# A change to a kernel

A Trainium2 kernel in raw Bass. Each change is traced through the code before it is run; then its result is given, and at the end why.

## The inputs

From the reference program:

~~~python
D_MODEL = 1024
BATCH = 1
SEQ = 128
DEPTH = 1
DEC_BATCH = 1
DEC_SEQ = 512
PAST_LEN = 128
GRID_W = 64
N_DIFF_HEADS = 4
DIFF_HEAD_DIM = 64
ATT_WIDTH = N_DIFF_HEADS * 2 * DIFF_HEAD_DIM
N_FOURIER_GROUPS = 4
FOURIER_GROUP_DIM = 128
FOURIER_WIDTH = N_FOURIER_GROUPS * FOURIER_GROUP_DIM
MIX_WIDTH = ATT_WIDTH + FOURIER_WIDTH
IN_WIDTH = 3 * ATT_WIDTH + FOURIER_WIDTH
ROPE_BASE = 10000.0
Q_BLOCK = 128
N_PEER_HEADS = 8
PEER_KEY_DIM = 256
N_KEYS = 128
N_EXPERTS = N_KEYS * N_KEYS
PEER_TOPK = 16
TOKEN_BLOCK = 128
EPS = 1e-6
kernel_name = "hybrid_diffattn_fnet_peer_dit_step"
_drawn_inputs = setup_inputs
def setup_inputs(seed: int = 0) -> dict:
    key = jax.random.key(seed)
    ks = jax.random.split(key, 24)
    f32 = jnp.float32
    nrm = lambda k, shp, sc: jax.random.normal(k, shp, f32) * sc
    D = D_MODEL
    cshape = (DEC_BATCH, DEPTH, PAST_LEN, N_DIFF_HEADS, 2 * DIFF_HEAD_DIM)
    return {
        "x_prompt": nrm(ks[0], (BATCH, SEQ, D), 1.0),
        "x_sample": nrm(ks[1], (DEC_BATCH, DEC_SEQ, D), 1.0),
        "cache_k": nrm(ks[2], cshape, 1.0),
        "cache_v": nrm(ks[3], cshape, 1.0),
        "c": nrm(ks[4], (DEC_BATCH, D), 1.0),
        "c_ctx": nrm(ks[5], (D,), 1.0),
        "w_mod": nrm(ks[6], (DEPTH, D, 6 * D), D ** -0.5),
        "b_mod": nrm(ks[7], (DEPTH, 6 * D), 0.01),
        "norm1_g": 1.0 + nrm(ks[8], (DEPTH, D), 0.05),
        "w_in": nrm(ks[9], (DEPTH, D, IN_WIDTH), D ** -0.5),
        "lam_q1": nrm(ks[10], (DEPTH, DIFF_HEAD_DIM), 0.1),
        "lam_k1": nrm(ks[11], (DEPTH, DIFF_HEAD_DIM), 0.1),
        "lam_q2": nrm(ks[12], (DEPTH, DIFF_HEAD_DIM), 0.1),
        "lam_k2": nrm(ks[13], (DEPTH, DIFF_HEAD_DIM), 0.1),
        "subln_g": 1.0 + nrm(ks[14], (DEPTH, 2 * DIFF_HEAD_DIM), 0.05),
        "w_fourier": nrm(ks[15], (DEPTH, N_FOURIER_GROUPS, FOURIER_GROUP_DIM, FOURIER_GROUP_DIM), FOURIER_GROUP_DIM ** -0.5),
        "w_out": nrm(ks[16], (DEPTH, MIX_WIDTH, D), MIX_WIDTH ** -0.5),
        "norm2_g": 1.0 + nrm(ks[17], (DEPTH, D), 0.05),
        "w_query": nrm(ks[18], (DEPTH, D, N_PEER_HEADS * PEER_KEY_DIM), D ** -0.5),
        "sub_keys": nrm(ks[19], (DEPTH, N_PEER_HEADS, 2, N_KEYS, PEER_KEY_DIM // 2), (PEER_KEY_DIM // 2) ** -0.5),
        "expert_u": nrm(ks[20], (DEPTH, N_EXPERTS, D), D ** -0.5),
        "expert_v": nrm(ks[21], (DEPTH, N_EXPERTS, D), 0.5),
        "final_g": 1.0 + nrm(ks[22], (D,), 0.05),
    }
def setup_inputs(seed=0):
    import zlib
    import numpy as np
    out = dict(_drawn_inputs(seed))
    spreads = {}
    factors = {'lam_q1': 5.712}
    for name, (base, spread) in spreads.items():
        noise = np.random.default_rng([zlib.crc32(name.encode()), seed]).standard_normal(out[name].shape)
        drawn = base * np.exp(spread * noise) if base else spread * noise
        out[name] = __import__('jax').numpy.asarray(drawn.astype(out[name].dtype))
    for name, factor in factors.items():
        out[name] = (out[name] * factor).astype(out[name].dtype)
    return out
~~~

## The kernel

This version passes the check below. Parts that the changes do not touch are left out, as marked.

~~~python
import math
from contextlib import ExitStack
import numpy as np
import concourse.bass as bass
from concourse import mybir
ds = bass.ds
P = 128
D = 1024
KD = D // P
NBLK = 5
NSMP = 4
H = 4
DH = 64
NC = 512
HC = NC // 2
MOD_CH = 12
# ... lines 17 to 19 left out
PH = 8
# ... lines 21 to 27 left out
WRING = 3
NB1 = NKEY
NDEN = 3
TD = NDEN * P
PAIRS = NB1 // 2
SPARSE = (4, 0)
RPB = 4
RR = 8
SEG = NB1 // 4
ORDER = (1, 2, 3, 4, 0)
FIN = (4, 0, 1, 2, 3)
QUAD = 4
QUADS = P // QUAD
HALFQ = QUADS // 2
LR, RR1 = 4, 4
# ... lines 43 to 56 stand in the diff
        jobs += [(("fcos",) + u, "act"), (("fsin",) + u, "dve")]
        if i:
            jobs.append((("fmix",) + units[i - 1], "act"))
    jobs.append((("fmix",) + units[-1], "act"))
    return jobs
def _phase2_jobs():
    jobs = []
    for b in range(NBLK):
        jobs += [(("merge", b, half), "dve") for half in range(2)]
    for b in range(NBLK):
        jobs += [(("h2T", b, half), "act") for half in range(2)]
    def query(b, g):
        return [(("query", b, g), "act"), (("score", b, g), "dve")]
    jobs += query(ORDER[0], 0) + query(ORDER[0], 1)
    for n, b in enumerate(ORDER):
        jobs += query(b, 2) + query(b, 3)
        if n + 1 < NBLK:
            jobs += query(ORDER[n + 1], 0) + query(ORDER[n + 1], 1)
    return jobs
class Banks:
    def __init__(self, jobs, nbanks):
        self.pos = {name: n for n, (name, _) in enumerate(jobs)}
        self.who = [w for _, w in jobs]
        self.nbanks = nbanks
        self.total = len(jobs)
    def emptied(self, n):
        return self.who[n], sum(w == self.who[n] for w in self.who[:n + 1])
    def count(self, who):
        return sum(w == who for w in self.who)
def program(nc, xall, condT, w_mod, b_mod, norm1_g, w_in, lam4, subln_g, w_fourier, w_out, norm2_g,
# ... lines 87 to 90 left out
    B1, B2 = Banks(_phase1_jobs(), 8), Banks(_phase2_jobs(), 4)
    ctx = ExitStack()
    with ctx:
        def sb(name, shape, dt=f32):
            return ctx.enter_context(nc.sbuf_tensor(name, shape, dt))
        def sem(name):
            return ctx.enter_context(nc.semaphore(name))
# ... lines 98 to 102 left out
        ss = sb("ss", [P, NBLK])
        rstd = sb("rstd", [P, NBLK])
        amax = sb("amax", [P, 2, 2])
        asum = sb("asum", [P, 2, 2])
        ss4 = sb("ss4", [P, 2, H])
        iota = sb("iota", [P, NKEY])
        places = sb("places", [P, TOPK], bf16)
        idx = sb("idx", [P, 2, SLOTS], u32)
        idxn = sb("idxn", [P, 2, RR], u32)
        gates = sb("gates", [P, 2, SLOTS])
        dots = sb("dots", [P, 2, SLOTS])
        sel = sb("sel", [P, 2, SLOTS])
        gsum = sb("gsum", [P, 2, PH])
# ... lines 116 to 134 stand in the diff
        mixT = cutout(WO + WRING * KD * NC, 5120).rearrange("p (k t) -> p k t", k=KD)
        G2 = cutout(G2O, 2048).rearrange("p (c d) -> p c d", c=2)
        M = cutout(MO, 6144).rearrange("p (c w d) -> p c w d", c=2, w=3)
        SC2, SH2, G1 = range(3)
        h2T = cutout(MO, 5120).rearrange("p (k t) -> p k t", k=KD)
        fing = cutout(MO + 5120, 1024)
        wq7 = cutout(BO + 1024, 2048)
        wq = cutout(CO, 7 * 2048).rearrange("p (k n) -> p k n", k=7)
        keys = cutout(BO + 3072, 2048).rearrange("p (g n) -> p g n", g=16)
        gbuf = cutout(WO, NKEY * P).rearrange("p (i t) -> p i t", i=NKEY)
        lhs1 = [cutout(lo + w * 512, 512).rearrange("p (t n) -> p t n", t=QUAD)
                for lo in (WO + 16384, MO + 5120) for w in range(2)]
        rhs1 = [cutout(CO + 14336 + w * 512, 512).rearrange("p (t n) -> p t n", t=QUAD) for w in range(2)] + [rhs_more[:, :, :],
                cutout(XO + 1280, 512).rearrange("p (t n) -> p t n", t=QUAD)]
        onehot = cutout(XO, 1024).bitcast(bf16).rearrange("p (s j) -> p s j", j=TOPK)
        cand = cutout(XO + 2048, 2 * NCAND).rearrange("p (h n) -> p h n", h=2)
        rest = [cutout(lo, 256).rearrange("p (w n) -> p w n", w=2) for lo in (XO + 2304, XO + 256)]
        cand2 = [cutout(lo, NCAND) for lo in (XO + 2304, XO + 256)]
        idxf = cutout(XO + 2560, 128).bitcast(bf16).rearrange("p (h w j) -> p h w j", h=PH, w=2)
        top = cutout(XO + 2816, 128).rearrange("p (h j) -> p h j", h=PH)
        ranks = cutout(XO + 2688, 128).bitcast(bf16).rearrange("p (w n) -> p w n", w=2)
        far, rowf, colf, lowf = [cutout(XO + lo, 64).bitcast(bf16) for lo in (2944, 3008, 2208, 2432)]
        def flat(t):
            return t[:, :, :].rearrange("p h j -> p (h j)")
        qTq = cutout(XO + 3072, 512).rearrange("p (g t) -> p g t", g=4)
        identb, onesb, downb = [cutout(XO + 1024 + 64 * i, 64).bitcast(bf16) for i in range(3)]
        selT = cutout(XO + 3584, 512).rearrange("p (r w t) -> p r w t", r=2, w=2)
        sel1 = cutout(XO + 4096, 128).bitcast(bf16).rearrange("p (r n) -> p r n", r=2)
        best = cutout(XO + 4352, 256).rearrange("p (h w j) -> p h w j", h=PH, w=2)
        besti = cutout(XO + 4608, 256).bitcast(u32).rearrange("p (h w j) -> p h w j", h=PH, w=2)
        pos = cutout(XO + 4864, 128).bitcast(u32).rearrange("p (h j) -> p h j", h=PH)
        posb = cutout(XO + 4992, 128).bitcast(u32).rearrange("p (h j) -> p h j", h=PH)
        accS = cutout(XO, 2 * D).rearrange("p (s d) -> p s d", s=2)
        H2s = cutout(XO + 2 * D, D)
# ... lines 169 to 176 left out
        hT_hi, hT_lo = sb("hT_hi", [P, KD, TD], f32r), sb("hT_lo", [P, KD, TD], f32r)
        U_hi, U_lo = sb("U_hi", [P, 2, KD, P], f32r), sb("U_lo", [P, 2, KD, P], f32r)
        U_in = sb("U_in", [P, 2, KD, P])
        rows_mid = sb("rows_mid", [P, 2, D])
        rowr = ([cutout(BO + 1024 + r * D, D) for r in range(4)] + [rows_mid[:, r, :] for r in range(2)]
                + [rows_late[:, r, :] for r in range(2)])
        tmp2 = [U_in[:, 0].rearrange("p k n -> p (k n)"), U_in[:, 1].rearrange("p k n -> p (k n)"), V_in[:, 0]]
        creg = cutout(CO, 15360)
        bmod = cutout(CO, 6144, slice(0, 1))
        gbc = creg[:, 6144:8192].rearrange("p (w d) -> p w d", w=2)
        rows = creg[:, 8192:8704].rearrange("p (r n) -> p r n", r=2)
        M1 = creg[:, 9216:13312].rearrange("p (c w d) -> p c w d", c=2, w=2)
        sil = creg[:, 13824:14336].rearrange("p (k c m) -> p k c m", k=KD, c=2)
        cond = creg[:, 14336:14352].rearrange("p (k c) -> p k c", k=KD)
        sig = creg[:, 14352:14368].rearrange("p (k c) -> p k c", k=KD)
        lamv = creg[:, 14368:14624].rearrange("p (w e) -> p w e", w=4)
        kT = creg[:, 0:3072].rearrange("p (h t) -> p h t", h=H)
        qT = creg[:, 3072:5632].rearrange("p (h t) -> p h t", h=H)
        V = creg[:, 5632:8704].rearrange("p (b n) -> p b n", b=6)
        WtT = creg[:, 8704:9984].rearrange("p (r s n) -> p r s n", r=2, s=5)
        ropet = creg[:, 9984:11008].rearrange("p (w n) -> p w n", w=2)
# ... lines 198 to 203 stand in the diff
        wf = creg[:, 14848:15360].rearrange("p (g n) -> p g n", g=4)
        x1_d = nc.dram_tensor("x1_scratch", (NBLK * P, D), f32, kind="Internal").ap()
        gates_d = nc.dram_tensor("gates_scratch", (NB1, P, TD), f32, kind="Internal").ap()
        h2_d = nc.dram_tensor("h2_scratch", (P, D), f32, kind="Internal").ap()
        ps = ctx.enter_context(nc.psum_tensor("ps", [P, 8, NC], f32))
        s_x = sem("s_x"); s_cond = sem("s_cond"); s_const = sem("s_const"); s_bmod = sem("s_bmod")
        s_gbc = sem("s_gbc"); s_kc = sem("s_kc"); s_vc = sem("s_vc"); s_rope = sem("s_rope")
        s_dft = sem("s_dft"); s_wq = sem("s_wq"); s_keys = sem("s_keys"); s_fing = sem("s_fing")
        s_chunk = [sem(f"s_chunk{i}") for i in range(WRING)]
        s_chunk_used = sem("s_chunk_used")
        s_xr = [sem(f"s_xr{b}") for b in range(NBLK)]
# ... lines 215 to 221 stand in the diff
        s_wT = sem("s_wT"); s_wTc = sem("s_wTc"); s_pv = sem("s_pv"); s_praw = sem("s_praw"); s_asq = sem("s_asq"); s_avar = sem("s_avar")
        s_arstd = sem("s_arstd"); s_att = sem("s_att"); s_attT = sem("s_attT"); s_mix = sem("s_mix")
        s_fill2 = sem("s_fill2"); s_act2 = sem("s_act2"); s_dve2 = sem("s_dve2")
        s_x1 = sem("s_x1"); s_sq2 = sem("s_sq2"); s_var2 = sem("s_var2"); s_rstd2 = sem("s_rstd2"); s_h2 = sem("s_h2")
        s_top = sem("s_top"); s_gexp = sem("s_gexp"); s_idx = sem("s_idx"); s_gate = sem("s_gate")
        s_staged = sem("s_staged"); s_ix = sem("s_ix")
        s_spill = sem("s_spill"); s_xf = sem("s_xf"); s_wq7 = sem("s_wq7")
        s_selT = sem("s_selT"); s_selfill = sem("s_selfill"); s_diff = sem("s_diff"); s_dsq = sem("s_dsq"); s_lhs1 = sem("s_lhs1"); s_rhs1 = sem("s_rhs1")
        s_gq = sem("s_gq"); s_gev = sem("s_gev"); s_gout = [sem(f"s_gout{i}") for i in range(2)]
        s_hThi = sem("s_hThi"); s_hTlo = sem("s_hTlo"); s_acc0 = sem("s_acc0")
        s_uin = [sem(f"s_uin{i}") for i in range(2)]
        s_vin = [sem(f"s_vin{i}") for i in range(2)]
        s_gin = [sem(f"s_gin{i}") for i in range(2)]
        s_uhi = sem("s_uhi"); s_ulo = sem("s_ulo"); s_vhi = sem("s_vhi"); s_vlo = sem("s_vlo")
        s_a = sem("s_a"); s_ge = sem("s_ge"); s_c = sem("s_c"); s_chi = sem("s_chi"); s_clo = sem("s_clo")
        s_v = sem("s_v"); s_h2out = sem("s_h2out"); s_h2in = sem("s_h2in")
        s_row = [sem(f"s_row{i}") for i in range(RR)]
        s_used = sem("s_used"); s_gelu = sem("s_gelu"); s_coef = sem("s_coef")
        s_x2 = sem("s_x2"); s_sq3 = sem("s_sq3"); s_var3 = sem("s_var3"); s_rstd3 = sem("s_rstd3"); s_y = sem("s_y")
        s_step = sem("s_step"); s_setp = sem("s_setp")
        DFT_C = MOD_CH + IN_CH
        OUT_C = DFT_C + 1
        CHUNKS = OUT_C + OUT_CH
        IN_ORDER = {"k": 0, "q": 1, "v": 2, "f": 3}
# ... lines 246 to 249 left out
        dftS = chunk[:, DFT_C % WRING].rearrange("p (m s) n -> p m s n", m=2)
        w_query_v = w_query.rearrange("(k p) n -> p k n", p=P)
        UNITS = [(b, h) for b in range(NBLK) for h in range(H)]
        block = ctx.enter_context(nc.Block())
        @block.sync
        def _(sp):
            for i in range(CHUNKS):
                if i == 1:
                    sp.dma_start(X, xall.rearrange("(b p) d -> p b d", p=P)).then_inc(s_x, 16)
                if i >= WRING:
                    sp.wait_ge(s_chunk_used, i - WRING + 1)
                if i < MOD_CH:
                    src = w_mod_v[:, :, i * NC:(i + 1) * NC]
                elif i < DFT_C:
                    c = [IN_COL[x] for x in ("k", "q", "v", "f")][i - MOD_CH]
                    src = w_in_v[:, :, c * NC:(c + 1) * NC]
                elif i == DFT_C:
                    src = dft_seq_d
                else:
                    c = i - OUT_C
                    src = w_out_v[:, :, c * NC:(c + 1) * NC]
                sp.dma_start(chunk[:, i % WRING], src).then_inc(s_chunk[i % WRING], 16)
                if i == DFT_C - 1:
                    sp.wait_ge(s_h1, NBLK)
                    sp.dma_start(dftC, dft_ch_d).then_inc(s_dft, 16)
# ... lines 275 to 297 left out
            for b in range(1, NDEN + 1):
                for half in range(2):
                    sp.wait_ge(s_gev, QUADS * (b - 1) + QUADS // 2 * (half + 1))
                    t0 = half * (P // 2)
                    sp.dma_start(gates_d[:, :, (b - 1) * P + t0:(b - 1) * P + t0 + P // 2].rearrange("i p t -> p i t"),
                                 gbuf[:, :, t0:t0 + P // 2]).then_inc(s_gout[half], 16)
# ... lines 304 to 306 left out
            for half in range(2):
                sp.wait_ge(s_gout[half], 16 * NDEN)
# ... lines 309 to 339 left out
            for n, b in enumerate(FIN):
# ... lines 341 to 344 left out
        def _(pool):
# ... lines 346 to 349 left out
            def spread_mod(j):
                pool.wait_ge(s_rows, j + 1)
                part, half = j // 2, j % 2
                for q in range(4):
                    c = q % 2
                    cols = slice(half * NC + q // 2 * HC, half * NC + (q // 2 + 1) * HC)
                    if part < 2:
                        dst = M1[:, c, 1 - part, cols]
                    else:
                        dst = G2[:, c, cols] if part == 5 else M[:, c, {2: G1, 3: SH2, 4: SC2}[part], cols]
                    pool.partition_broadcast(dst, rows[32 * q:32 * q + 1, j % 2, :], P).then_inc(s_bc, 1)
# ... lines 361 to 366 left out
            for j in range(4, MOD_CH):
                spread_mod(j)
            pool.wait_ge(s_bc, 4 * MOD_CH)
# ... lines 370 to 375 left out
            def stage_rows(k, i, g, count):
                at = (2 * i + g) * RR
                src = idx[:, k, at:at + RR] if isinstance(i, int) else idx[:, k, ds(at, RR)]
                pool.tensor_copy(idxn[:, g, :], src).then_inc(s_ix, 1)
                pool.wait_ge(s_ix, 2 * i + g + count + 1)
                pool.sem_inc(s_staged, 1)
            def fetch(table, i, g, count, row, first):
                if not first and row % 2 == 0:
                    pool.wait_ge(s_used, ((2 * i + g + count) * RR + row) - RR + 2)
# ... lines 385 to 389 left out
            def sixteen(table, k, i, count, first=False):
                for g in range(2):
                    stage_rows(k, i, g, count)
                    for row in range(RR):
                        fetch(table, i, g, count, row, first and g == 0)
            pool.wait_ge(s_idx, 1)
            pool.wait_ge(s_fill2, B2.total)
            for half in range(2):
                pool.wait_ge(s_gout[half], 16 * NDEN)
# ... lines 399 to 402 left out
            for n, (table, k) in enumerate(((expert_u, 1), (expert_v, 0), (expert_v, 1))):
                with pool.Fori(0, SLOTS // 16) as i:
                    sixteen(table, k, i, (n + 1) * SLOTS // RR)
            for n, b in enumerate(FIN):
# ... lines 407 to 409 left out
        def _(act):
# ... lines 411 to 428 left out
            def bank1(*name):
                i = B1.pos[name]
                act.wait_ge(s_fill1, i + 1)
                return ps[:, i % 8, :]
            for j in range(MOD_CH):
                src = bank1("mod", j)
                if j >= 2:
                    act.wait_ge(s_bc, 4 * (j - 1))
                act.copy(rows[:, j % 2, :], src[:, 0:HC]).then_inc(s_rows, 1)
                act.wait_ge(s_rows, j + 1)
                act.nop().then_inc(s_act1, 1)
            def heads_out(name, dst):
                act.activation(dst, bank1(*name).rearrange("p (h t) -> p h t", h=H), ACT.Copy,
                               scale=DH ** -0.5 if name[1] == "q" else 1.0).then_inc(s_act1, 1)
            act.wait_ge(s_mod2, 1)
            act.wait_ge(s_h1, NBLK)
            act.dma_start(ropec[:, 0], cos_d).then_inc(s_rope, 16)
# ... lines 446 to 455 stand in the diff
                        if ci:
                            act.wait_ge(s_fill1, B1.pos[("headT", "k", NBLK - 1)] + 1)
                            act.wait_ge(s_out, 16)
                        act.copy(heads[:, 0, :], bank1("z", c, 0)).then_inc(s_act1, 1)
                        if ci == 0:
                            act.wait_ge(s_act1, B1.emptied(B1.pos[("z", "k", 0)])[1])
                            act.dma_start(state_k, heads[:, 0, :]).then_inc(s_out, 16)
                    else:
# ... lines 464 to 477 stand in the diff
            units = [(s, g) for s in range(2) for g in range(4)]
            def mix_out(u):
                s, g = u
                src = bank1("fmix", s, g)
                if s == 0:
                    act.copy(mixT[:, 4 + g, 0:P], src[:, 0:P]).then_inc(s_act1, 1)
                else:
                    act.copy(mixT[:, 4 + g, P:NBLK * P], src).then_inc(s_act1, 1)
            for i, u in enumerate(units):
                w = NC if u[0] else P
                src = bank1("fcos", *u)
                act.copy(fstage[:, i % 2, 0, 0:w], src[:, 0:w]).then_inc(s_act1, 1)
# ... lines 490 to 494 left out
            def exps(i):
                b, h = UNITS[i]
                for m in range(2):
# ... lines 498 to 502 left out
                    dst = probs[:, i % 2, m, 0:z_ * n_].rearrange("p (z n) -> p z n", n=n_)
                    act.activation(dst, ps[:, 2 * m:2 * m + z_, 0:n_], ACT.Exp, bias=amax[:, i % 2, m:m + 1],
                                   accum_out=asum[:, i % 2, m:m + 1]).then_inc(s_exp, 1)
            def weights_out(i):
# ... lines 507 to 510 left out
                if b == 0:
                    act.copy(WtT[:, i % 2, 0, :], ps[:, 4, 0:P]).then_inc(s_wTc, 1)
                else:
                    act.copy(WtT[:, i % 2, 0:4, :], ps[:, 4, :].rearrange("p (s n) -> p s n", s=4))
                    act.copy(WtT[:, i % 2, 4, :], ps[:, 5, 0:P]).then_inc(s_wTc, 1)
            def att_squares(b):
# ... lines 517 to 519 left out
                act.copy(att, ps[:, 6, :]).then_inc(s_praw, 1)
# ... lines 521 to 525 left out
            def att_out(b):
                act.wait_ge(s_attT, b + 1)
                act.activation(mixT[:, 0:4, b * P:(b + 1) * P], ps[:, 7, :].rearrange("p (h t) -> p h t", h=H),
# ... lines 529 to 543 left out
            def bank2(*name):
                i = B2.pos[name]
                act.wait_ge(s_fill2, i + 1)
                return ps[:, i % 4, :]
            act.wait_ge(s_h2, NBLK)
            for b in range(NBLK):
                for half in range(2):
                    src = bank2("h2T", b, half).rearrange("p (k t) -> p k t", k=4)
                    act.copy(h2T[:, 4 * half:4 * half + 4, b * P:(b + 1) * P], src).then_inc(s_act2, 1)
            def one_hot(q):
# ... lines 554 to 556 left out
                act.activation(lhs1[q % LR], ps[:, 6 + q % 2, :].rearrange("p (t n) -> p t n", t=QUAD),
# ... lines 558 to 560 left out
            def dense_gates(b, p):
                q = (b - 1) * QUADS + p
                act.wait_ge(s_gq, q + 1)
                act.copy(gbuf[:, :, p * QUAD:(p + 1) * QUAD],
                         ps[:, 4 + q % 2, :].rearrange("p (t n) -> p n t", t=QUAD)).then_inc(s_gev, 1)
                if p + LR - 1 < QUADS:
                    one_hot(q + LR - 1)
            def query_out(b, g):
                act.copy(qTq, bank2("query", b, g).rearrange("p (g t) -> p g t", g=4)).then_inc(s_act2, 1)
            def sel_out(b):
                act.wait_ge(s_selfill, b)
                act.copy(selT[:, b % 2], ps[:, 6, 0:2 * P].rearrange("p (w t) -> p w t", w=2)).then_inc(s_selT, 1)
# ... lines 573 to 577 left out
            for n, b in enumerate(ORDER):
# ... lines 579 to 582 left out
                for p in range(QUADS):
                    if p % 8 == 7 and p // 8 < len(ahead):
                        query_out(*ahead[p // 8])
                    if p == HALFQ and n + 1 == NBLK:
                        act.wait_ge(s_fill2, B2.total)
                        act.copy(hT_hi[:, :, :], h2T[:, :, P:P + TD]).then_inc(s_hThi, 1)
# ... lines 589 to 597 left out
            def split_u(n, r, k):
                act.wait_ge(s_uin[r], 16 * k)
                act.copy(U_hi[:, r], U_in[:, r]).then_inc(s_uhi, 1)
            def split_v(n, r, k, first):
# ... lines 602 to 604 left out
                act.copy(V_hi[:, r], V_in[:, r]).then_inc(s_vhi, 1)
            def experts(i, first, last):
                for j in range(2):
# ... lines 608 to 611 left out
                    act.activation(act_t[:, j], ps[:, j, 0:TD], ACT.Gelu).then_inc(s_ge, 1)
# ... lines 613 to 615 left out
                    act.copy(C_hi[:, j], act_t[:, j]).then_inc(s_chi, 1)
# ... lines 617 to 634 left out
            for n, b in enumerate(FIN):
                act.wait_ge(s_x2, n + 1)
                dst = accS[:, SPARSE.index(b)] if b in SPARSE else tmp2[b - 1]
                act.activation(dst, XF[:, b], ACT.Square, accum_out=ss[:, b:b + 1]).then_inc(s_sq3, 1)
        @block.vector
        def _(dve):
# ... lines 641 to 657 left out
            link(dve.tensor_tensor(lam[:, 4:5], lam[:, 3:4], lam[:, 2:3], ALU.subtract))
# ... lines 659 to 673 left out
            dve.wait_ge(s_bc, 4 * MOD_CH)
# ... lines 675 to 678 left out
            def bank1(*name):
                i = B1.pos[name]
                dve.wait_ge(s_fill1, i + 1)
                return ps[:, i % 8, :]
            def rope(c, b, count):
                z = bank1("z", c, b)
                if b >= 2:
                    dve.wait_ge(s_fill1, B1.pos[("headT", c, b - 2)] + 1)
                elif c == "q":
                    dve.wait_ge(s_fill1, B1.pos[("headT", "k", 3)] + 1)
                if count:
                    dve.wait_ge(s_dve1, count)
                out = heads[:, b % 2, :]
                zg = z.rearrange("p (g e) -> p g e", g=8)
                t0 = ropet[:, 0, :].rearrange("p (g e) -> p g e", g=8)
                t1 = ropet[:, 1, :].rearrange("p (g u w e) -> p g u w e", g=8, u=2, w=2)
                zu = z.rearrange("p (g u w e) -> p g u w e", g=8, u=2, w=2)
                cos = ropec[:, 0, b - 1, :].unsqueeze(1).broadcast_to([P, 8, DH])
                sin = ropec[:, 1, b - 1, :].rearrange("p (u w e) -> p u w e", u=2, w=2)
                dve.tensor_tensor(t0, zg, cos, ALU.mult)
                for w in range(2):
                    sw = sin[:, :, w, :].unsqueeze(1).broadcast_to([P, 8, 2, 16])
                    ins = dve.tensor_tensor(t1[:, :, :, w, :], zu[:, :, :, 1 - w, :], sw, ALU.mult)
                steps[0] += 1
# ... lines 703 to 716 stand in the diff
                w = NC if u[0] else P
                src = bank1("fsin", *u)
                if i >= 2:
                    dve.wait_ge(s_fill1, B1.pos[("fmix",) + units[i - 2]] + 1)
                dve.tensor_copy(fstage[:, i % 2, 1, 0:w], src[:, 0:w]).then_inc(s_dve1, 1)
            dve.wait_ge(s_lam, 1)
            def neg_max(i):
                b, h = UNITS[i]
                z_, n_ = (1, P) if b == 0 else (2, KEYS_S // 2)
                for m in range(2):
                    dve.wait_ge(s_scores, 2 * i + m + 1)
                    if i >= 2:
                        dve.wait_ge(s_exp, 2 * (i - 2) + m + 1)
                    dve.tensor_reduce(amax[:, i % 2, m:m + 1], ps[:, 2 * m:2 * m + z_, 0:n_], AX.XY, ALU.max,
# ... lines 731 to 759 left out
            def bank2(*name):
                i = B2.pos[name]
                dve.wait_ge(s_fill2, i + 1)
                return ps[:, i % 4, :]
# ... lines 764 to 771 left out
            for b in range(NBLK):
                c = min(b, 1)
                dve.wait_ge(s_xr[b], 16)
                for half in range(2):
                    cols = slice(half * NC, (half + 1) * NC)
                    src = bank2("merge", b, half)
                    dve.tensor_tensor(H2[b][:, cols], src, M[:, c, G1, cols], ALU.mult).then_inc(s_dve2, 1)
                    dve.wait_ge(s_dve2, B2.emptied(B2.pos[("merge", b, half)])[1])
# ... lines 780 to 788 left out
            def gate_quads(b, count):
                for _ in range(count if b else 0):
                    gate_rows(b, quads[0] % QUADS)
                    quads[0] += 1
            def key_tops(b, g, bd=0, share=(0, 0, 0)):
# ... lines 794 to 797 left out
                for c, (hh, w) in enumerate(chains):
# ... lines 799 to 804 left out
                for c, (hh, w) in enumerate(chains):
# ... lines 806 to 808 left out
                for c, (hh, w) in enumerate(chains):
# ... lines 810 to 814 left out
            def pair_tops(g, bd=0, share=(0, 0, 0)):
                hs = slice(2 * g, 2 * g + 2)
# ... lines 817 to 829 left out
                for hh in range(2):
                    h = 2 * g + hh
                    dve.wait_ge(s_step, done[hh])
                    dve.max_index(pos[:, h, 0:8], top[:, h, 0:8], cand[:, hh, :])
# ... lines 834 to 838 left out
                for hh in range(2):
                    h = 2 * g + hh
                    dve.wait_ge(s_step, done[hh])
                    done[hh] = note(dve.max_index(pos[:, h, 8:16], top[:, h, 8:16], cand2[hh]))
            def select(n, bd=0, share=(0, 0, 0, 0)):
                b = ORDER[n]
                link(dve.tensor_copy(gsum[:, 1, :], top[:, :, 0]))
                dve.tensor_tensor(top[:, :, :], top[:, :, :],
                                  gsum[:, 1, :].unsqueeze(2).broadcast_to([P, PH, TOPK]),
                                  ALU.subtract).then_inc(s_top, 1)
                link(dve.tensor_copy(idxf.rearrange("p h w j -> p (h w j)"), besti[:, :, :, :].rearrange("p h w j -> p (h w j)")))
                dve.tensor_scalar(posb[:, :, :], pos[:, :, :], 3, None, ALU.logical_shift_right)
                link(dve.tensor_scalar(pos[:, :, :], pos[:, :, :], 7, None, ALU.bitwise_and))
                link(dve.scalar_tensor_tensor(out=far, in0=flat(posb), scalar=9.0, in1=flat(pos),
# ... lines 853 to 855 left out
                link(dve.tensor_tensor(lowf, flat(pos), far, ALU.subtract))
# ... lines 857 to 880 left out
            def gate_rows(b, p):
# ... lines 882 to 886 left out
                for t in range(QUAD):
                    at = p * QUAD + t
# ... lines 889 to 904 left out
            for n, b in enumerate(ORDER):
                bd = n if 1 <= n <= NDEN else 0
                ranking(n, b, bd, (1, 2, 1), (0, 1, 1), (2, 2, 2, 3))
                if n + 1 == NBLK:
                    dve.wait_ge(s_hThi, 1)
                    dve.tensor_tensor(hT_lo[:, :, :], h2T[:, :, P:P + TD], hT_hi[:, :, :].bitcast(f32),
                                      ALU.subtract).then_inc(s_hTlo, 1)
                gate_weights(n)
            def split_u(n, r):
                dve.wait_ge(s_uhi, n + 1)
                dve.tensor_tensor(U_lo[:, r], U_in[:, r], U_hi[:, r].bitcast(f32), ALU.subtract).then_inc(s_ulo, 1)
            def split_v(n, r):
                dve.wait_ge(s_vhi, n + 1)
                dve.tensor_tensor(V_lo[:, r], V_in[:, r], V_hi[:, r].bitcast(f32), ALU.subtract).then_inc(s_vlo, 1)
            def experts(i, last, row):
                for j in range(2):
# ... lines 921 to 929 left out
                    dve.tensor_tensor(C_lo[:, j], act_t[:, j], C_hi[:, j].bitcast(f32), ALU.subtract).then_inc(s_clo, 1)
# ... lines 931 to 934 left out
            def dot_row(k):
                def go(i, q):
# ... lines 937 to 939 left out
                    at = (i - 16 * k) * 8 + q
                    dst = dots[:, k, at:at + 1] if isinstance(at, int) else dots[:, k, ds(at, 1)]
                    dve.scalar_tensor_tensor(out=rowr[q], in0=rowr[q], scalar=1.0, in1=h2row[k],
                                             op0=ALU.mult, op1=ALU.mult, accum_out=dst).then_inc(s_used, 1)
                return go
            def add_row(k):
                def go(i, q):
                    dve.wait_ge(s_row[q], 16 * (i + 1))
                    dve.wait_ge(s_used, i * 8 + q)
                    at = (i - 32 - 16 * k) * 8 + q
                    c = dots[:, k, at:at + 1] if isinstance(at, int) else dots[:, k, ds(at, 1)]
# ... lines 951 to 957 left out
            def residual(n):
# ... lines 959 to 966 left out
                else:
                    dve.wait_ge(s_v, NB1)
                    a = tmp2[b - 1]
                    link(dve.tensor_tensor(a.rearrange("p (h d) -> p h d", h=2), ps[:, 2 * b:2 * b + 2, :],
# ... lines 971 to 986 left out
            dve.memset(cutout(XO, 2 * D), 0.0).then_inc(s_acc0, 1)
# ... lines 988 to 1008 left out
        def _(pe):
            def bank1(*name):
                i = B1.pos[name]
                if i >= 8:
                    who, n = B1.emptied(i - 8)
                    pe.wait_ge(s_act1 if who == "act" else s_dve1, n)
                return ps[:, i % 8, :]
            def chunk_ready(i):
                pe.wait_ge(s_chunk[i % WRING], 16 * (i // WRING + 1))
# ... lines 1018 to 1020 left out
            for j in range(MOD_CH):
                out = bank1("mod", j)
                chunk_ready(j)
                for k in range(KD):
                    for q in range(4):
                        last = nc.tensor.matmul(out[32 * q:32 * q + 32, 0:HC], sil[:, k, q % 2, :],
                                                chunk[:, j % WRING, k, q // 2 * HC:(q // 2 + 1) * HC],
                                                start=(k == 0), stop=False)
                last.then_inc(s_chunk_used, 1)
                for q in range(4):
                    at = j * NC + q // 2 * HC
                    last = nc.tensor.matmul(out[32 * q:32 * q + 32, 0:HC], ones[:, :], bmod[:, at:at + HC],
                                            start=False, stop=True)
                last.then_inc(s_fill1, 1)
# ... lines 1035 to 1037 left out
            for h in range(H):
                last = nc.tensor.transpose(out[:, h * P:(h + 1) * P], ktc[:, h * P:(h + 1) * P], ident[:, :])
            last.then_inc(s_fill1, 1)
            for b in range(NBLK):
                pe.wait_ge(s_h1, b + 1)
                for half in range(2):
                    out = bank1("hT", b, half)
                    for k in range(4):
                        last = nc.tensor.transpose(out[:, k * P:(k + 1) * P],
                                                   H1[:, b, (4 * half + k) * P:(4 * half + k + 1) * P], ident[:, :])
                    last.then_inc(s_fill1, 1)
            def z(c, b):
                i = MOD_CH + IN_ORDER[c]
# ... lines 1051 to 1060 stand in the diff
                    pe.nop().then_inc(s_chunk_used, 1)
            def headT(c, b):
                out = bank1("headT", c, b)
                who, n = B1.emptied(B1.pos[("z", c, b)])
                pe.wait_ge(s_act1 if who == "act" else s_dve1, n)
# ... lines 1066 to 1080 stand in the diff
                nc.tensor.matmul(bank1("fold", m), dftC[:, 2 * m, :], wf, start=True, stop=True).then_inc(s_fill1, 1)
            units = [(s, g) for s in range(2) for g in range(4)]
            def fourier_pos(u):
                s, g = u
                for m, name in enumerate(("fcos", "fsin")):
                    out = bank1(name, s, g)
                    fcols = slice(g * P, (g + 1) * P)
                    if s == 0:
                        last = nc.tensor.matmul(out[:, 0:P], F[:, 0, fcols], dftC[:, m, :], start=True, stop=True)
                    else:
                        for b in range(NSMP):
                            last = nc.tensor.matmul(out, F[:, 1 + b, fcols], dftS[:, m, b, :], start=(b == 0), stop=(b == NSMP - 1))
                    last.then_inc(s_fill1, 1)
            def fourier_ch(u):
                s, g = u
                i = units.index(u)
                w = NC if s else P
                out = bank1("fmix", s, g)
                pe.wait_ge(s_act1, B1.emptied(B1.pos[("fcos", s, g)])[1])
                pe.wait_ge(s_dve1, B1.emptied(B1.pos[("fsin", s, g)])[1])
                nc.tensor.matmul(out[:, 0:w], fold[:, 0, g, :], fstage[:, i % 2, 0, 0:w], start=True, stop=False)
                nc.tensor.matmul(out[:, 0:w], fold[:, 1, g, :], fstage[:, i % 2, 1, 0:w], start=False, stop=True).then_inc(s_fill1, 1)
            pe.wait_ge(s_act1, B1.emptied(B1.pos[("z", "f", NBLK - 1)])[1])
            for i, u in enumerate(units):
# ... lines 1105 to 1108 left out
            pe.wait_ge(s_fill1, B1.total)
            pe.nop().then_inc(s_chunk_used, 1)
            pe.wait_ge(s_act1, B1.count("act"))
            pe.wait_ge(s_dve1, B1.count("dve"))
            pe.wait_ge(s_vc, 16)
            def scores(i):
                b, h = UNITS[i]
                for m in range(2):
                    if i:
                        pe.wait_ge(s_exp, 2 * (i - 1) + m + 1)
                    part = slice(DH * m, DH * m + DH)
                    q = qT[part, h, b * P:(b + 1) * P]
                    if b == 0:
                        last = nc.tensor.matmul(ps[:, 2 * m, 0:P], q, kT[part, h, 0:P], start=True, stop=True)
                    else:
                        for z_ in range(2):
                            k0 = P + z_ * (KEYS_S // 2)
                            last = nc.tensor.matmul(ps[:, 2 * m + z_, 0:KEYS_S // 2], q, kT[part, h, k0:k0 + KEYS_S // 2],
# ... lines 1127 to 1130 left out
            def weightsT(i):
# ... lines 1132 to 1134 left out
                for s in range(key_blocks(UNITS[i][0])):
                    last = nc.tensor.transpose(ps[:, 4 + s // 4, (s % 4) * P:(s % 4) * P + P],
                                               Wt[:, i % 2, s * P:(s + 1) * P], ident[:, :])
                last.then_inc(s_wT, 1)
            def products(i):
# ... lines 1140 to 1144 left out
                for s in range(nk):
                    vb = 0 if b == 0 else 1 + s
                    last = nc.tensor.matmul(ps[:, 6, h * P:(h + 1) * P], WtT[:, i % 2, s, :], V[:, vb, h * P:(h + 1) * P],
                                            start=(s == 0), stop=(s == nk - 1))
                last.then_inc(s_pv, 1)
            def attT(b):
# ... lines 1151 to 1153 left out
                for h in range(H):
                    last = nc.tensor.transpose(ps[:, 7, h * P:(h + 1) * P], att[:, h * P:(h + 1) * P], ident[:, :])
# ... lines 1156 to 1166 left out
            def bank2(*name):
                i = B2.pos[name]
                if i >= 4:
                    who, n = B2.emptied(i - 4)
                    pe.wait_ge(s_act2 if who == "act" else s_dve2, n)
                return ps[:, i % 4, :]
# ... lines 1173 to 1176 left out
            for b in range(NBLK):
                for half in range(2):
                    out = bank2("merge", b, half)
                    for k in range(KD):
                        last = nc.tensor.matmul(out, mixT[:, k, b * P:(b + 1) * P], chunk[:, (OUT_C + half) % WRING, k, :],
                                                start=(k == 0), stop=(k == KD - 1))
                    last.then_inc(s_fill2, 1)
            for b in range(NBLK):
                pe.wait_ge(s_h2, b + 1)
                for half in range(2):
                    out = bank2("h2T", b, half)
                    for k in range(4):
                        last = nc.tensor.transpose(out[:, k * P:(k + 1) * P],
                                                   H2[b][:, (4 * half + k) * P:(4 * half + k + 1) * P], ident[:, :])
                    last.then_inc(s_fill2, 1)
            def query(b, g, j):
                i = B2.pos[("query", b, g)]
                out = bank2("query", b, g) if j == 0 else ps[:, i % 4, :]
                c = (4 * g + j) * P
                for k in range(KD):
                    last = nc.tensor.matmul(out[:, j * P:(j + 1) * P], wq[:, k, c:c + P] if k < 7 else wq7[:, c:c + P],
                                            h2T[:, k, b * P:(b + 1) * P],
                                            start=(k == 0), stop=(k == KD - 1))
                if j == 3:
                    last.then_inc(s_fill2, 1)
            def score(b, g):
                out = bank2("score", b, g)
                pe.wait_ge(s_act2, B2.emptied(B2.pos[("query", b, g)])[1])
# ... lines 1205 to 1212 left out
            def selT_fill(b):
                pe.wait_ge(s_gate, b)
                out = ps[:, 6, :]
                if b > 1:
                    pe.wait_ge(s_dsq, QUADS * (b - 1))
                for w, src in enumerate((sel[:, 0, :], gates[:, 1, :])):
                    last = nc.tensor.transpose(out[:, w * P:(w + 1) * P], src, ident[:, :])
# ... lines 1220 to 1248 left out
            pe.wait_ge(s_act2, B2.emptied(B2.pos[("h2T", NBLK - 1, 1)])[1])
# ... lines 1250 to 1277 left out
            def sums_v(n, j, start, stop):
                pe.wait_ge(s_clo, n + 1)
                pe.wait_ge(s_vlo, n + 1)
                for b in range(NDEN):
                    tok = slice(b * P, (b + 1) * P)
# ... lines 1283 to 1294 left out
            pe.wait_ge(s_act2, B2.count("act"))
            pe.wait_ge(s_dve2, B2.count("dve"))
# ... lines 1297 to 1350 left out
~~~

## The check

Each version is built for the chip and then run in the instruction-level simulator with its race detector on. The run must end, and the outputs must be finite and agree with the reference within bounds. A version can fail by a data race, a semaphore race, a deadlock, NaN or inf, wrong values, a read of memory that it has not written, or a refusal by the build. The simulator fills memory that was never written with NaN and refuses most reads of bytes that still belong to an earlier tile. The race detector takes semaphore waits and drains, with what follows from them, as order. Queue order serves between TensorE's matmuls and transposes, except in the row-tile case below; on another engine it does not order a compute instruction's write after an earlier compute instruction's read, whatever the distance. It also counts as data races, when nothing orders them, two engines on one PSUM bank and 32-partition quadrant, reads included; two matmuls from different row tiles of one tiling mode into one bank and quadrant; and two Pool instructions in which different Q7 cores both read or both write the same 16 partitions, the cores being counted from each operand's start partition. A wait on an engine's compute instruction covers its earlier compute instructions. Most reads of SBUF or PSUM bytes last written under another tensor's name are refused, padding included.

## Change 1, to the kernel above

~~~diff
--- before.py
+++ after.py
@@ -43,14 +43,14 @@
 def _phase1_jobs():
     jobs = [(("mod", j), "act") for j in range(MOD_CH)]
     jobs.append((("keyT", "cache"), "act"))
-    jobs += [(("hT", b, half), "act") for b in range(NBLK) for half in range(2)]
-    for c in ("k", "q"):
+    jobs += [(("hT", b, half), "dve") for b in range(NBLK) for half in range(2)]
+    for c, turned in (("k", None), ("q", "k"), ("v", "q"), ("f", None)):
         for b in range(NBLK):
-            jobs.append((("z", c, b), "act" if b == 0 else "dve"))
-            if b >= 1:
+            jobs.append((("z", c, b), "dve" if c in ("k", "q") and b else "act"))
+            if b and c in ("k", "q"):
                 jobs.append((("headT", c, b - 1), "act"))
-        jobs.append((("headT", c, NBLK - 1), "act"))
-    jobs += [(("z", c, b), "act") for c in ("v", "f") for b in range(NBLK)]
+            if b == 0 and turned:
+                jobs.append((("headT", turned, NBLK - 1), "act"))
     jobs += [(("fold", 0), "act"), (("fold", 1), "dve")]
     units = [(s, g) for s in range(2) for g in range(4)]
     for i, u in enumerate(units):
@@ -116,19 +116,24 @@
         rhs_more = sb("rhs_more", [P, QUAD, NKEY])
         XO, G2O, MO, BO, WO, CO = 0, 5120, 7168, 13312, 18432, 35840
         ARENA = 51200
+        with ExitStack() as over:
+            def laid(name, shape, dt):
+                return over.enter_context(nc.sbuf_tensor(name, shape, dt))
+            HT_lo = laid("HT_lo", [P, KD, NBLK * P], f32r)
+            over_gap = laid("over_gap", [P, BO - G2O], f32)
+            HT_hi = laid("HT_hi", [P, KD, NBLK * P], f32r)
+            w_lo = laid("w_lo", [P, WRING, KD, NC], f32r)
+            w_hi = laid("w_hi", [P, KD, NC], f32r)
         arena = sb("arena", [P, WO])
         with nc.sbuf_tensor("arena_w", [P, ARENA - WO], f32) as arena_w:
             pass
         def cutout(lo, n, rows=slice(0, P)):
             return arena[rows, lo:lo + n] if lo < WO else arena_w[rows, lo - WO:lo - WO + n]
         X = cutout(XO, 5120).rearrange("p (b d) -> p b d", b=NBLK)
-        F = cutout(XO, 2560).rearrange("p (b n) -> p b n", b=NBLK)
         fstage = cutout(XO + 2560, 2048).rearrange("p (r m n) -> p r m n", r=2, m=2)
-        dftC = cutout(XO + 4608, 384).rearrange("p (m n) -> p m n", m=3)
         Wt = cutout(XO, 1280).rearrange("p (r n) -> p r n", r=2)
         probs = cutout(XO + 1280, 2560).rearrange("p (r m n) -> p r m n", r=2, m=2)
         junk = cutout(BO, D)
-        HT = cutout(BO, 5120).rearrange("p (k t) -> p k t", k=KD)
         chunk = cutout(WO, WRING * KD * NC).rearrange("p (r k n) -> p r k n", r=WRING, k=KD)
         H1 = cutout(WO + WRING * KD * NC, 5120).rearrange("p (b d) -> p b d", b=NBLK)
         H2 = [cutout(BO, D)] + [cutout(WO + (MOD_CH + IN_CH) % WRING * KD * NC + b * D, D) for b in range(NSMP)]
@@ -198,6 +203,8 @@
         heads = creg[:, 11008:12032].rearrange("p (r n) -> p r n", r=2)
         ropec = creg[:, 12032:12544].rearrange("p (w b e) -> p w b e", w=2, b=NSMP)
         ktc = creg[:, 13312:13824]
+        F = creg[:, 9984:12544].rearrange("p (b n) -> p b n", b=NBLK)
+        dftC = creg[:, 12544:12928].rearrange("p (m n) -> p m n", m=3)
         att = creg[:, 12544:13056]
         squares = creg[:, 9984:10496]
         fold = creg[:, 13824:14848].rearrange("p (m g n) -> p m g n", m=2, g=4)
@@ -215,7 +222,7 @@
         s_out = sem("s_out")
         s_set = sem("s_set"); s_exps = sem("s_exps"); s_sil = sem("s_sil")
         s_lamsum = sem("s_lamsum"); s_lamexp = sem("s_lamexp"); s_lam = sem("s_lam")
-        s_fill1 = sem("s_fill1"); s_act1 = sem("s_act1"); s_dve1 = sem("s_dve1")
+        s_fill1 = sem("s_fill1"); s_hthi = sem("s_hthi"); s_whi = sem("s_whi"); s_wlo = sem("s_wlo"); s_wused = sem("s_wused"); s_act1 = sem("s_act1"); s_dve1 = sem("s_dve1")
         s_rows = sem("s_rows"); s_bc = sem("s_bc")
         s_sq1 = sem("s_sq1"); s_var1 = sem("s_var1"); s_rstd1 = sem("s_rstd1"); s_h1 = sem("s_h1"); s_mod2 = sem("s_mod2")
         s_scores = sem("s_scores"); s_amax = sem("s_amax"); s_exp = sem("s_exp"); s_w = sem("s_w")
@@ -446,10 +453,20 @@
             act.dma_start(ropec[:, 1], sin_d).then_inc(s_rope, 16)
             act.dma_start(V[:, 1, :], cache_v).then_inc(s_vc, 16)
             heads_out(("keyT", "cache"), kT[:, :, P:2 * P])
+            def weights_high(ci):
+                i = MOD_CH + ci
+                act.wait_ge(s_chunk[i % WRING], 16 * (i // WRING + 1))
+                for k in range(KD):
+                    if ci == 0:
+                        act.wait_ge(s_fill1, B1.pos[("hT", k // 2, 1)] + 1)
+                    else:
+                        act.wait_ge(s_wused, KD * (ci - 1) + k + 1)
+                    act.copy(w_hi[:, k, :], chunk[:, i % WRING, k, :]).then_inc(s_whi, 1)
             for b in range(NBLK):
                 for half in range(2):
                     src = bank1("hT", b, half).rearrange("p (k t) -> p k t", k=4)
-                    act.copy(HT[:, 4 * half:4 * half + 4, b * P:(b + 1) * P], src).then_inc(s_act1, 1)
+                    act.copy(HT_hi[:, 4 * half:4 * half + 4, b * P:(b + 1) * P], src).then_inc(s_hthi, 1)
+            weights_high(0)
             for ci, c in enumerate(("k", "q")):
                 for b in range(NBLK):
                     if b == 0:
@@ -464,14 +481,19 @@
                         dst = kT if c == "k" else qT
                         at = (b - 1) * P if c == "q" or b == 1 else b * P
                         heads_out(("headT", c, b - 1), dst[:, :, at:at + P])
-                dst, at = (kT, 5 * P) if c == "k" else (qT, 4 * P)
-                heads_out(("headT", c, NBLK - 1), dst[:, :, at:at + P])
+                    if b == 0 and ci:
+                        heads_out(("headT", "k", NBLK - 1), kT[:, :, 5 * P:6 * P])
+                    if b == NBLK - 1:
+                        weights_high(ci + 1)
             for b in range(NBLK):
                 vb = 0 if b == 0 else b + 1
                 act.copy(V[:, vb, :], bank1("z", "v", b)).then_inc(s_act1, 1)
                 if b == 0:
                     act.wait_ge(s_act1, B1.emptied(B1.pos[("z", "v", 0)])[1])
                     act.dma_start(state_v, V[:, 0, :]).then_inc(s_out, 16)
+                    heads_out(("headT", "q", NBLK - 1), qT[:, :, 4 * P:5 * P])
+                if b == NBLK - 2:
+                    weights_high(3)
             for b in range(NBLK):
                 act.copy(F[:, b, :], bank1("z", "f", b)).then_inc(s_act1, 1)
             act.copy(fold[:, 0], bank1("fold", 0).rearrange("p (g n) -> p g n", g=4)).then_inc(s_act1, 1)
@@ -703,14 +725,30 @@
                 ins.then_inc(s_step, 1)
                 dve.wait_ge(s_step, steps[0])
                 dve.tensor_tensor(out, ropet[:, 0, :], ropet[:, 1, :], ALU.add).then_inc(s_dve1, 1)
+            def weights_low(ci):
+                slot = (MOD_CH + ci) % WRING
+                for k in range(KD):
+                    dve.wait_ge(s_whi, KD * ci + k + 1)
+                    dve.tensor_tensor(w_lo[:, slot, k, :], chunk[:, slot, k, :], w_hi[:, k, :].bitcast(f32),
+                                      ALU.subtract).then_inc(s_wlo, 1)
+            for b in range(NBLK):
+                for half in range(2):
+                    dve.wait_ge(s_hthi, 2 * b + half + 1)
+                    at = (slice(None), slice(4 * half, 4 * half + 4), slice(b * P, (b + 1) * P))
+                    dve.tensor_tensor(HT_lo[at], ps[:, B1.pos[("hT", b, half)] % 8, :].rearrange("p (k t) -> p k t", k=4),
+                                      HT_hi[at].bitcast(f32), ALU.subtract).then_inc(s_dve1, 1)
+            weights_low(0)
             dve.wait_ge(s_rope, 32)
-            count = 0
-            for c in ("k", "q"):
+            count = 2 * NBLK
+            for ci, c in enumerate(("k", "q")):
                 for b in range(1, NBLK):
                     if b == 2 and c == "k":
                         dve.wait_ge(s_out, 16)
+                    if b == NBLK - 1:
+                        weights_low(ci + 1)
                     rope(c, b, count)
                     count += 1
+            weights_low(3)
             dve.tensor_copy(fold[:, 1], bank1("fold", 1).rearrange("p (g n) -> p g n", g=4)).then_inc(s_dve1, 1)
             units = [(s, g) for s in range(2) for g in range(4)]
             for i, u in enumerate(units):
@@ -1051,10 +1089,17 @@
                 out = bank1("z", c, b)
                 if b == 0:
                     chunk_ready(i)
-                pe.wait_ge(s_act1, B1.emptied(B1.pos[("hT", b, 1)])[1])
+                pe.wait_ge(s_dve1, B1.emptied(B1.pos[("hT", b, 1)])[1])
+                tok = slice(b * P, (b + 1) * P)
                 for k in range(KD):
-                    last = nc.tensor.matmul(out, HT[:, k, b * P:(b + 1) * P], chunk[:, i % WRING, k, :],
-                                            start=(k == 0), stop=(k == KD - 1))
+                    if b == 0:
+                        pe.wait_ge(s_wlo, KD * IN_ORDER[c] + k + 1)
+                    nc.tensor.matmul(out, HT_hi[:, k, tok], w_hi[:, k, :], start=(k == 0), stop=False)
+                    last = nc.tensor.matmul(out, HT_lo[:, k, tok], w_hi[:, k, :], start=False, stop=False)
+                    if b == NBLK - 1:
+                        last.then_inc(s_wused, 1)
+                    last = nc.tensor.matmul(out, HT_hi[:, k, tok], w_lo[:, i % WRING, k, :],
+                                            start=False, stop=(k == KD - 1))
                 last.then_inc(s_fill1, 1)
                 if b == NBLK - 1:
                     pe.wait_ge(s_fill1, B1.pos[("z", c, b)] + 1)
@@ -1066,15 +1111,13 @@
                 for h in range(H):
                     last = nc.tensor.transpose(out[:, h * P:(h + 1) * P], heads[:, b % 2, h * P:(h + 1) * P], ident[:, :])
                 last.then_inc(s_fill1, 1)
-            for c in ("k", "q"):
+            for c, turned in (("k", None), ("q", "k"), ("v", "q"), ("f", None)):
                 for b in range(NBLK):
                     z(c, b)
-                    if b:
+                    if b and c in ("k", "q"):
                         headT(c, b - 1)
-                headT(c, NBLK - 1)
-            for c in ("v", "f"):
-                for b in range(NBLK):
-                    z(c, b)
+                    if b == 0 and turned:
+                        headT(turned, NBLK - 1)
             pe.wait_ge(s_dft, 32)
             chunk_ready(DFT_C)
             for m in range(2):
~~~

### Trace

1. The diff, hunk by hunk.
- `_phase1_jobs`: the hT jobs go to "dve". The last headT of k and q moves behind z(q,0) and z(v,0).
- Layout: an `ExitStack` named `over` lays out HT_lo, over_gap, HT_hi, w_lo and w_hi before `arena`, then frees them. HT goes away, as do F and dftC at XO.
- creg: F is at 9984..12544, dftC at 12544..12928.
- Semaphores: s_hthi, s_whi, s_wlo, s_wused.
- ACT: `weights_high`, HT_hi copies, moved heads_out.
- DVE: `weights_low`, HT_lo subtraction, `count = 2 * NBLK`.
- PE z: three f32r matmuls per k. PE loop: new headT order.

2. Addresses, in 4-byte words from the arena start. HT_lo has 8*640 = 5120 words, 0..5120, over X. over_gap has 13312-5120 = 8192 words, up to 13312, so G2 and M are untouched. HT_hi is 13312..18432, the old HT place. w_lo has 3*8*512 = 12288, 18432..30720, exactly `chunk`. w_hi has 4096, 30720..34816, inside H1 (30720..35840). The sizes are multiples of 512 words, so no padding should shift them. The temporary peak of 34816 words is below ARENA = 51200.

3. Does HT_lo overwrite X while X is still needed? Its first write waits for `s_hthi` 1. ACT passes `act.wait_ge(s_h1, NBLK)` before any hT copy, so all five H1 blocks, and the X reads behind them, are complete. This also orders a DVE write after DVE's own earlier reads, where queue order would not serve. The lines that build H1 are left out.

4. Does w_hi damage H1? w_hi[k] occupies 512k..512k+512 of H1, which is block k//2. `act.wait_ge(s_fill1, B1.pos[("hT", k // 2, 1)] + 1)` waits for both transposes of that block. For k=7 it is block 3. Closed. mixT later reuses the bytes, but its first ACT write waits for an fmix fill, after every z matmul.

5. w_lo lies on its own source. Per k, ACT reads chunk and writes w_hi with `s_whi`. DVE waits for KD*ci+k+1, reads chunk and w_hi, and writes w_lo elementwise at the same addresses. The chunk read therefore sees bytes last written by the DMA under arena_w, and PE reads w_lo under w_lo. Slots: ci=0 is chunk 12, slot 0; ci=1 slot 1; ci=2 slot 2; ci=3 is chunk 15, slot 0.
The chunk 15 load needs `s_chunk_used` 13, raised after z(k,4) has filled. PE waited for s_wlo 1..8 before that, so the DVE write and PE reads are behind it. The dft chunk 16 in slot 1 waits for 14, after q. OUT chunks 17 and 18 wait for 15 and 16. Each reload rewrites the slot under arena_w.

6. Can w_hi be overwritten early? For ci=1, k=0 ACT waits for s_wused 1. That increment sits on the HT_lo matmul at b=4, the last reader of w_hi[0]; the third matmul reads w_lo. DVE's read of w_hi[0] precedes s_wlo 1, for which PE waited. For ci=3, k=7 the wait is 24, and z(v,4) supplies 24.

7. Job positions: mod 0..11, keyT 12, hT 13..22, z(k,0) 23, z(k,4) 30, headT(k,3) 31, z(q,0) 32, headT(k,4) 33, z(q,4) 40, headT(q,3) 41, z(v,0) 42, headT(q,4) 43, v 44..47, f 48..52, fold 53 and 54. PE issues the same order. ACT counts: z(q,0), headT(k,4), headT(q,0), and later z(v,0), headT(q,4), z(v,1): job order. DVE: ten hT, four ropes, four ropes, fold 1. `emptied` therefore names the right value.

8. Does ACT deadlock at z(q,0)? It first waits for the headT(k,4) fill, 34. PE needs for that z(k,4) emptied by rope, and bank 33%8 = 1 freed by headT(k,0), position 25. Neither needs ACT's z(q,0) copy.
DVE holds rope(k,4) behind weights_low(1), which needs s_whi 9..16. ACT does weights_high(1) after the headT(k,3) copy. That headT needs rope(k,3), already done, and z(k,4) needs hT(4,1), emptied at s_dve1 10. No cycle. The q pass is alike with weights 2.
For v, ACT stops after z(v,3) for s_wused 17..24. z(v,4) uses bank 47%8 = 7, freed by headT(q,2) at 39, so PE proceeds. z(f,0) needs position 40, emptied by rope(q,4), and s_wlo 25..32. weights_low(3) follows that rope. Closed.

9. heads: rope(q,1) waits for the headT(k,3) fill. z(q,0)'s copy waits for headT(k,4), the last reader of heads[0]. rope(q,2) waits for headT(q,0). The `count` wait starts at 10 and then covers each previous rope's sum, because weights_low increments only s_wlo; ropet is safe.

10. PSUM: hT banks are read by ACT, then DVE. The DVE read waits for s_hthi 2b+half+1, and PE's reuse waits on s_dve1, which implies both. At position 21 PE waits for s_dve1 1, obtainable after s_hthi 1. The Trainium skill's bank-and-quadrant rule on collisions is met. The subtraction has one PSUM input and one SBUF input, which is legal on VectorE.

11. F covers ropet, heads and ropec. Is F[0] written while a rope or headT still reads? ACT waits for the z(f,0) fill. PE issued headT(q,4) before it, having waited for rope(q,4), and the fill covers earlier PE instructions. dftC covers the end of M1 (9216..13312); its DMA waits for s_h1 5. att and squares reuse these bytes after attention fills, behind the Fourier matmuls. Would the left-out SP lines 275 to 297 write this area sooner? They are not printed; wq covers all of kT and qT as well, so its load must already come late.

12. fstage at XO+2560 now lies over HT_lo. Both first writers wait for fcos or fsin fills, after z(f,4). Wt and probs come later still and are written before they are read.

13. Operands: both sides of each matmul are f32r, written by ACT or DVE as f32r, the pattern of U_hi and U_lo. `start` is only on k=0's first matmul and `stop` on k=7's third, in one bank. The dropped term is HT_lo times w_lo, second order in the rounding. The Trainium skill does not give f32r's width, but the expert sums rest on the same split. Ranking by top-16 is where a tiny shift could matter.

14. Semaphores: act's waits on s_chunk[0] for 80 and 96 precede the loads of chunks 15 and 18 by way of PE. The wait on s_out 16 precedes the state_v DMA. Four more semaphores leave the printed list under the 256 on the core, of which some are reserved.

15. Weighing: no fault is found in the printed lines. The riskiest access is w_lo written in place over chunk, closed by `dve.wait_ge(s_whi, KD * ci + k + 1)` and the s_wlo wait on PE. What remains is numerical drift in the ranking and the exact overlay of tensor names. The forecast is a pass.

Verdict before the run: it passes the check (chance of passing: 82 in 100).

### Result

The version passed the check. It also gave the right result on a Trainium2 chip.

## Why change 1 passed

A near version failed with a data race:

~~~text
RaceCondition: Single-core race (core 0)
READ(arena_w) without proper synchronization with prior op WRITE(arena_w) which is Activation instruction #65, but this READ is only synchronized with Activation instructions through #64.
Prior Instruction I-1012 : ACT TensorCopy wait:S[s_fill1]>=33 out=[dt.float32@arena_w_set+28416:[[32768, 128], [1, 512]]] in=[dt.float32@ps_set:[[4096, 128], [1, 512]]]  update:S[s_act1]++1
[cut]
~~~

From that version to this one:

~~~diff
--- before.py
+++ after.py
@@ -472,5 +472,4 @@
                     if b == 0:
                         if ci:
-                            heads_out(("headT", "k", NBLK - 1), kT[:, :, 5 * P:6 * P])
                             act.wait_ge(s_fill1, B1.pos[("headT", "k", NBLK - 1)] + 1)
                             act.wait_ge(s_out, 16)
@@ -483,4 +482,6 @@
                         at = (b - 1) * P if c == "q" or b == 1 else b * P
                         heads_out(("headT", c, b - 1), dst[:, :, at:at + P])
+                    if b == 0 and ci:
+                        heads_out(("headT", "k", NBLK - 1), kT[:, :, 5 * P:6 * P])
                     if b == NBLK - 1:
                         weights_high(ci + 1)
~~~

The risk is the order in which ACT raises `s_act1`. `_phase1_jobs` puts z(q,0) at position 32 and the last k headT at 33. `emptied` counts ACT jobs in that order: 12 mod, keyT, z(k,0) and four k headT make 18, so z(q,0) is 19 and headT(k,4) is 20.

In this version ACT runs `act.copy(heads[:, 0, :], bank1("z", c, 0)).then_inc(s_act1, 1)` first. The later `if b == 0 and ci:` line then drains headT(k,4). PE's wait in headT(q,0), for `B1.emptied(B1.pos[("z", c, b)])[1]` = 19, therefore means that `heads[:, 0, :]` is written.

The near version had `heads_out(("headT", "k", NBLK - 1), ...)` ahead of the copy. It raised 19 and the copy raised 20, so the wait passed one instruction early. The message agrees: Activation #65 is a copy that waits for `s_fill1`>=33 (32+1) and writes `arena_w` at 28416 = 35840 - 18432 + 11008, which is `heads[:, 0, :]`. The read is covered only through #64. The message does not name the reader; it is likely headT(q,0)'s transpose.

The deciding rule comes from the code: a counted wait names a job only if the engine drains jobs in list order. The message confirms it.

The trace in hindsight. The forecast was right. Step 7 decided it: it lists ACT's drains as z(q,0), headT(k,4), headT(q,0) and matches them to the job list, though it does not say which read depends on it. Step 15 calls the in-place `w_lo` the riskiest; the near run broke on the drain order instead.

Step 11 is false in "dftC covers the end of M1 (9216..13312)": dftC is 12544..12928, inside M1 and 384 words short of its end.

Step 3 (how H1 is built) and step 11 (the wq load) rested partly on left-out lines. The clean run settles for the check the doubts over tensor-name overlay in steps 2 and 5, the wq load, and ranking drift in step 13; the chip run also gave the right result.

To carry over. When a change reorders a job list whose positions define semaphore counts, write out each draining engine's increments in program order and match them to the list. Pay most heed where one job's copy is the data that a later counted wait guards.
